# Routing on the Vector engine reworked: pruned top-16 pair candidates, index decoding split into its own trips, fewer waits and a shifted schedule in the row-gather stream

A Trainium2 kernel in raw Bass, reviewed for correctness before it was run.

## The reference

~~~python
import math
import jax, jax.numpy as jnp
from jax import lax
import numpy as np
D_MODEL = 1024
BATCH = 1
SEQ = 1024
DEPTH = 1
MIX_WIDTH = D_MODEL
SGU_WIDTH = MIX_WIDTH // 2
SGU_GROUPS = 8
SGU_GROUP_DIM = SGU_WIDTH // SGU_GROUPS
CHUNK = 128
DIFF_WIDTH = MIX_WIDTH - SGU_WIDTH
DIFF_HEADS = 4
DIFF_HEAD_DIM = DIFF_WIDTH // (2 * DIFF_HEADS)
DIFF_V_DIM = 2 * DIFF_HEAD_DIM
Q_BLOCK = 128
REL_BUCKETS = 32
REL_MAX_DIST = 128
PEER_HEADS = 8
PEER_N_KEYS = 128
PEER_EXPERTS = PEER_N_KEYS * PEER_N_KEYS
PEER_TOPK = 16
PEER_KEY_DIM = 256
PEER_HALF = PEER_KEY_DIM // 2
PEER_TOKEN_BLOCK = 128
IN_COLS = 2 * SGU_WIDTH + 3 * DIFF_WIDTH
N_ADA = 6
EPS = 1e-6
kernel_name = "hybrid_sgu_diffattn_peer_block"
def rms_norm(x, g):
    xf = x.astype(jnp.float32)
    y = xf * lax.rsqrt(jnp.mean(xf * xf, axis=-1, keepdims=True) + EPS)
    return (y * g.astype(jnp.float32)).astype(x.dtype)
def layer_norm(x, g, b):
    xf = x.astype(jnp.float32)
    mu = jnp.mean(xf, axis=-1, keepdims=True)
    var = jnp.mean(jnp.square(xf - mu), axis=-1, keepdims=True)
    y = (xf - mu) * lax.rsqrt(var + EPS)
    return (y * g.astype(jnp.float32) + b.astype(jnp.float32)).astype(x.dtype)
def rel_bucket(dist):
    n = jnp.maximum(dist, 0)
    max_exact = REL_BUCKETS // 2
    nf = jnp.maximum(n, 1).astype(jnp.float32)
    large = max_exact + (jnp.log(nf / max_exact) / math.log(REL_MAX_DIST / max_exact)
                         * (REL_BUCKETS - max_exact)).astype(jnp.int32)
    large = jnp.minimum(large, REL_BUCKETS - 1)
    return jnp.where(n < max_exact, n, large)
def spatial_gating(u, v, ln_g, ln_b, w_s, b_s):
    B, S, _ = v.shape
    v = layer_norm(v, ln_g, ln_b)
    nc = S // CHUNK
    vc = v.reshape(B, nc, CHUNK, SGU_GROUPS, SGU_GROUP_DIM)
    w = w_s * jnp.tril(jnp.ones((CHUNK, CHUNK), w_s.dtype))
    mixed = jnp.einsum('gts,bcsgd->bctgd', w, vc) + b_s.T[None, None, :, :, None]
    return u * mixed.reshape(B, S, SGU_WIDTH)
def diff_attention(q, k, v, rel_bias, lam, subln_g, lam_init):
    B, S = q.shape[:2]
    nq = S // Q_BLOCK
    scale = DIFF_HEAD_DIM ** -0.5
    qb = q.reshape(B, nq, Q_BLOCK, DIFF_HEADS, 2, DIFF_HEAD_DIM).transpose(1, 0, 2, 3, 4, 5)
    k_pos = jnp.arange(S)
    def block(args):
        q_blk, i = args
        q_pos = i * Q_BLOCK + jnp.arange(Q_BLOCK)
        dist = q_pos[:, None] - k_pos[None, :]
        bias = rel_bias[rel_bucket(dist)].astype(jnp.float32)
        logits = jnp.einsum('bqhcd,bkhcd->bhcqk', q_blk, k).astype(jnp.float32) * scale
        logits = logits + bias.transpose(2, 0, 1)[None, :, None]
        logits = jnp.where((dist >= 0)[None, None, None], logits, -jnp.inf)
        p = jax.nn.softmax(logits, axis=-1)
        attn = p[:, :, 0] - lam * p[:, :, 1]
        return jnp.einsum('bhqk,bkhe->bqhe', attn.astype(v.dtype), v)
    out = lax.map(block, (qb, jnp.arange(nq)))
    out = out.transpose(1, 0, 2, 3, 4).reshape(B, S, DIFF_HEADS, DIFF_V_DIM)
    out = rms_norm(out, subln_g) * (1.0 - lam_init)
    return out.reshape(B, S, DIFF_HEADS * DIFF_V_DIM)
def peer(h, w_query, sub_keys, expert_u, expert_v):
    B, S, D = h.shape
    T = B * S
    hf = h.reshape(T, D)
    q = (hf @ w_query).reshape(T, PEER_HEADS, 2, PEER_HALF)
    scores = jnp.einsum('thcd,hcnd->thcn', q, sub_keys).astype(jnp.float32)
    s1, i1 = lax.top_k(scores[:, :, 0], PEER_TOPK)
    s2, i2 = lax.top_k(scores[:, :, 1], PEER_TOPK)
    cand_s = (s1[..., :, None] + s2[..., None, :]).reshape(T, PEER_HEADS, PEER_TOPK * PEER_TOPK)
    cand_i = (i1[..., :, None] * PEER_N_KEYS + i2[..., None, :]).reshape(T, PEER_HEADS, PEER_TOPK * PEER_TOPK)
    top_s, pos = lax.top_k(cand_s, PEER_TOPK)
    idx = jnp.take_along_axis(cand_i, pos, axis=-1)
    gates = jax.nn.softmax(top_s, axis=-1).astype(h.dtype)
    nb = T // PEER_TOKEN_BLOCK
    def block(args):
        x_b, idx_b, g_b = args
        u = expert_u[idx_b]
        act = jax.nn.gelu(jnp.einsum('thkd,td->thk', u, x_b))
        vv = expert_v[idx_b]
        return jnp.einsum('thk,thkd->td', g_b * act, vv)
    out = lax.map(block, (hf.reshape(nb, PEER_TOKEN_BLOCK, D),
                          idx.reshape(nb, PEER_TOKEN_BLOCK, PEER_HEADS, PEER_TOPK),
                          gates.reshape(nb, PEER_TOKEN_BLOCK, PEER_HEADS, PEER_TOPK)))
    return out.reshape(B, S, D)
def setup_inputs(seed: int = 0) -> dict:
    key = jax.random.key(seed)
    ks = jax.random.split(key, 20)
    f32 = jnp.float32
    D = D_MODEL
    nrm = lambda k, shape, s: jax.random.normal(k, shape, f32) * s
    return {
        "x": nrm(ks[0], (BATCH, SEQ, D), 1.0),
        "c": nrm(ks[1], (BATCH, D), 1.0),
        "w_ada": nrm(ks[2], (DEPTH, D, N_ADA * D), 0.5 * D ** -0.5),
        "b_ada": nrm(ks[3], (DEPTH, N_ADA * D), 0.01),
        "norm_g": 1.0 + nrm(ks[4], (DEPTH, 4, D), 0.05),
        "w_in": nrm(ks[5], (DEPTH, D, IN_COLS), D ** -0.5),
        "sgu_ln_g": 1.0 + nrm(ks[6], (DEPTH, SGU_WIDTH), 0.05),
        "sgu_ln_b": nrm(ks[7], (DEPTH, SGU_WIDTH), 0.01),
        "sgu_w": nrm(ks[8], (DEPTH, SGU_GROUPS, CHUNK, CHUNK), CHUNK ** -0.5),
        "sgu_b": 1.0 + nrm(ks[9], (DEPTH, SGU_GROUPS, CHUNK), 0.1),
        "diff_lambda": nrm(ks[10], (DEPTH, 4, DIFF_HEAD_DIM), 0.1),
        "diff_subln_g": 1.0 + nrm(ks[11], (DEPTH, DIFF_V_DIM), 0.05),
        "rel_bias": nrm(ks[12], (REL_BUCKETS, DIFF_HEADS), 0.5),
        "w_out": nrm(ks[13], (DEPTH, MIX_WIDTH, D), MIX_WIDTH ** -0.5),
        "peer_w_query": nrm(ks[14], (DEPTH, D, PEER_HEADS * PEER_KEY_DIM), D ** -0.5),
        "peer_sub_keys": nrm(ks[15], (DEPTH, PEER_HEADS, 2, PEER_N_KEYS, PEER_HALF), PEER_HALF ** -0.5),
        "peer_u": nrm(ks[16], (DEPTH, PEER_EXPERTS, D), D ** -0.5),
        "peer_v": nrm(ks[17], (DEPTH, PEER_EXPERTS, D), D ** -0.5),
    }
def reference(x, c, w_ada, b_ada, norm_g, w_in, sgu_ln_g, sgu_ln_b, sgu_w, sgu_b,
              diff_lambda, diff_subln_g, rel_bias, w_out, peer_w_query, peer_sub_keys,
              peer_u, peer_v):
    B, S, D = x.shape
    for l in range(DEPTH):
        mod = (jax.nn.silu(c) @ w_ada[l] + b_ada[l]).reshape(B, N_ADA, D)
        shift1, scale1, gate1, shift2, scale2, gate2 = [mod[:, i, None, :] for i in range(N_ADA)]
        h = rms_norm(x, norm_g[l, 0]) * (1.0 + scale1) + shift1
        z = h @ w_in[l]
        zs = jax.nn.gelu(z[..., :2 * SGU_WIDTH])
        a_out = spatial_gating(zs[..., :SGU_WIDTH], zs[..., SGU_WIDTH:],
                               sgu_ln_g[l], sgu_ln_b[l], sgu_w[l], sgu_b[l])
        zd = z[..., 2 * SGU_WIDTH:]
        q = zd[..., :DIFF_WIDTH].reshape(B, S, DIFF_HEADS, 2, DIFF_HEAD_DIM)
        k = zd[..., DIFF_WIDTH:2 * DIFF_WIDTH].reshape(B, S, DIFF_HEADS, 2, DIFF_HEAD_DIM)
        v = zd[..., 2 * DIFF_WIDTH:].reshape(B, S, DIFF_HEADS, DIFF_V_DIM)
        lam_init = 0.8 - 0.6 * math.exp(-0.3 * l)
        lp = diff_lambda[l].astype(jnp.float32)
        lam = jnp.exp(jnp.sum(lp[0] * lp[1])) - jnp.exp(jnp.sum(lp[2] * lp[3])) + lam_init
        b_out = diff_attention(q, k, v, rel_bias, lam, diff_subln_g[l], lam_init)
        y = jnp.concatenate([a_out, b_out], axis=-1) @ w_out[l]
        x = x + gate1 * rms_norm(y, norm_g[l, 1])
        h = rms_norm(x, norm_g[l, 2]) * (1.0 + scale2) + shift2
        y = peer(h, peer_w_query[l], peer_sub_keys[l], peer_u[l], peer_v[l])
        x = x + gate2 * rms_norm(y, norm_g[l, 3])
    return x
_drawn_inputs = setup_inputs
def setup_inputs(seed=0):
    import zlib
    import numpy as np
    out = dict(_drawn_inputs(seed))
    spreads = {}
    factors = {'sgu_ln_b': 5.417}
    for name, (base, spread) in spreads.items():
        noise = np.random.default_rng([zlib.crc32(name.encode()), seed]).standard_normal(out[name].shape)
        drawn = base * np.exp(spread * noise) if base else spread * noise
        out[name] = __import__('jax').numpy.asarray(drawn.astype(out[name].dtype))
    for name, factor in factors.items():
        out[name] = (out[name] * factor).astype(out[name].dtype)
    return out
~~~

## The kernel before

This version passed the check below.

Parts that the change does not touch are left out, as marked.

~~~python
import math
import concourse.bass as bass
from concourse import mybir
from contextlib import ExitStack
import numpy as np
F32 = mybir.dt.float32
F32R = mybir.dt.float32r
U32 = mybir.dt.uint32
I32 = mybir.dt.int32
U16 = mybir.dt.uint16
ALU = mybir.AluOpType
ACT = mybir.ActivationFunctionType
AX = mybir.AxisListType
P = 128
D = 1024
DC = D // P
S = 1024
TT = S // P
HALF = 512
HEADS = 8
TOPK = 16
NKEY = 128
HC = 2 * HEADS
ETILES = NKEY
NQ = HC
LOWEST = -3.0e38
GT = 8
GBLK = 32
EPS = 1e-6
NG = 3
ND = TT - NG
T0 = NG * P
TD = ND * P
HD = TD // 2
NBUF = 6
PICKS = HEADS * TOPK
HEAD_STEPS = 3
GROUPS = ND * P // GT
LAG = 19
SETS = max(2, NG)
HELD = min(ND, 4) - (ND > 4)
class Rows:
    STEPS = 2 * NG * PICKS
    U_STEPS = NG * PICKS
    def __init__(self, nc, ctx, h_rows, u_rows, v_rows):
        sb = lambda n, s, d=F32: ctx.enter_context(nc.sbuf_tensor(n, s, d, side="right"))
        sem = lambda n: ctx.enter_context(nc.semaphore(n))
        self.h, self.u_rows, self.v_rows = h_rows, u_rows, v_rows
        self.buf = sb("fetched", [P, NBUF, D])
        self.at = sb("row_index", [P, NG, PICKS], U32)
        self.gate = sb("row_gate", [P, NG, PICKS])
        self.act = sb("row_act", [P, NG, PICKS])
        self.index_ready = sem("row_index_ready")
        self.fetched = [sem(f"fetched{i}") for i in range(NBUF)]
        self.consumed, self.gelu_done, self.coef_done = sem("row_consumed"), sem("row_gelu"), sem("row_coef")
# ... lines 56 to 58 left out
    def fetch(self, pool, nc, n):
        table, tile, k = self.step(n)
        if table == 0 and k % TOPK == 0:
            pool.wait_ge(self.index_ready, k // TOPK + 1)
        if n >= NBUF:
            pool.wait_ge(self.consumed, n - NBUF + 1)
        rows = (self.u_rows, self.v_rows)[table]
        nc.gpsimd.indirect_dma_start(self.buf[:, n % NBUF], None, rows,
                                     bass.IndirectOffsetOnAxis(ap=self.at[:, tile, k:k + 1], axis=0)).then_inc(self.fetched[n % NBUF], 16)
    def gelu(self, act, nc):
        act.wait_ge(self.consumed, self.U_STEPS)
        nc.scalar.activation(self.act[:], self.act[:], ACT.Gelu_apprx_tanh).then_inc(self.gelu_done, 1)
    def use(self, dve, nc, n, total=None):
        table, tile, k = self.step(n)
        if n == self.U_STEPS:
            dve.wait_ge(self.gelu_done, 1)
            nc.vector.tensor_tensor(self.act[:], self.act[:], self.gate[:], ALU.mult).then_inc(self.coef_done, 1)
            dve.wait_ge(self.coef_done, 1)
        dve.wait_ge(self.fetched[n % NBUF], 16 * (n // NBUF + 1))
        if n:
            dve.wait_ge(self.consumed, n)
        row, pick = self.buf[:, n % NBUF], self.act[:, tile, k:k + 1]
        if table == 0:
            nc.vector.tensor_tensor_reduce(out=row, in0=row, in1=self.h[:, tile], scale=1.0, scalar=0.0,
                                           op0=ALU.mult, op1=ALU.add, accum_out=pick).then_inc(self.consumed, 1)
        elif k == 0:
            nc.vector.tensor_scalar(total[:, tile], row, pick, None, ALU.mult).then_inc(self.consumed, 1)
        else:
            nc.vector.scalar_tensor_tensor(out=total[:, tile], in0=row, scalar=pick, in1=total[:, tile],
                                           op0=ALU.mult, op1=ALU.add).then_inc(self.consumed, 1)
def row_schedule():
    per_slot = [2] * 16 + [2, 3] * 32 + [4] * 16 + [3, 3, 4, 3] * 8
    done, steps, gelu_at = HEAD_STEPS * HEADS, [], None
    for e, want in enumerate(per_slot):
        if done < Rows.U_STEPS:
            want = min(want, Rows.U_STEPS - done)
        elif gelu_at is None:
            gelu_at, want = e, 0
        steps.append((done, done + want))
        done += want
    return steps, done, gelu_at
class Chain:
    def __init__(self, eng, sem):
        self.eng, self.sem, self.n = eng, sem, 0
    def done(self, ins):
        self.n += 1
        return ins.then_inc(self.sem, 1)
    def sync(self, back=0):
# ... lines 107 to 114 left out
def route_and_up(nc, h_hi, h_lo, stage, columns, ident, cols, keys_t, v_cols, v_in, a_in, g_raw, g_in, scores, act_d, gate_d, rows):
    with ExitStack() as ctx:
        sb = lambda n, s, d=F32: ctx.enter_context(nc.sbuf_tensor(n, s, d))
        sem = lambda n: ctx.enter_context(nc.semaphore(n))
        raw, c_hi, c_lo = columns.raw, columns.hi, columns.lo
        res = stage[:, 0:2 * S].rearrange("p (b t) -> p b t", b=2)
        sc_in = sb("sc_in", [P, 2, 2, NKEY])
        first_hot = sb("first_hot", [P, 2, GT, NKEY])
        distance = sb("key_distance", [P, GT, NKEY])
        second_gate = sb("second_gate", [P, 2, GT, NKEY])
        g_buf = sb("g_buf", [P, ETILES, GBLK])
        by_head = g_buf[:].rearrange("p j t -> p (j t)")
        keys = by_head[:, 0:HC * NKEY].rearrange("p (c n) -> p c n", c=HC)
        sc_out = by_head[:, HC * NKEY:2 * HC * NKEY].rearrange("p (c t n) -> p c t n", c=2, t=TT)
        iota = sb("iota", [P, NKEY])
        iota_i = sb("iota_i", [P, NKEY], I32)
        iota_k = sb("iota_k", [P, TOPK], U16)
        work = sb("work", [P, 2, NKEY])
        top = sb("top", [P, 2, SETS, TOPK])
        topi = sb("topi", [P, 2, SETS, TOPK], U16)
        cand = sb("cand", [P, SETS, TOPK, TOPK])
        cand2 = sb("cand2", [P, TOPK, TOPK])
        best = sb("best", [P, SETS, TOPK])
        pos = sb("pos", [P, SETS, TOPK], U16)
        pos2 = sb("pos2", [P, 2, SETS, TOPK], U16)
        pick = cand[:].rearrange("p i a b -> p (i a b)").bitcast(U16).rearrange("p (k a) -> p k a", a=TOPK)
        row_idx = sb("row_idx", [P, 2, SETS, TOPK])
        idx = sb("idx", [P, 2, PICKS])
        shifted = sb("shifted", [P, PICKS])
        expd = sb("expd", [P, HEADS, TOPK])
        esum = sb("esum", [P, NG * HEADS])
        einv = sb("einv", [P, NG * HEADS])
        rt = sb("rt", [P, 3, P])
        idx_t = sb("idx_t", [P, 2, P])
        gate_t = sb("gate_t", [P, P])
        minus_gate_t = sb("minus_gate_t", [P, P])
        ps_up = columns.ps
        ps_g = ctx.enter_context(nc.psum_tensor("ps_g", [P, 2, GT, NKEY], F32))
        ps_s = ps_g[:]
        keys_in = sem("keys_in")
        raw_in, hi_done, lo_done = columns.loaded, columns.hi_done, columns.lo_done
# ... lines 156 to 174 left out
        def _(sp):
# ... lines 176 to 188 left out
            for c in range(2):
                sp.wait_ge(sc_stored[c], 16 * HEADS)
            def next_scores(i):
                if i >= 2:
                    sp.wait_ge(head_read, NG * HEADS + i - 1)
                sp.dma_start(sc_in[:, i % 2], heads[NG * HEADS + i]).then_inc(sc_loaded[i % 2], 16)
            next_scores(0)
            next_scores(1)
# ... lines 197 to 214 left out
        def _(act):
# ... lines 216 to 235 left out
            def gates_copy(g):
                if g == 0:
                    for c in range(2):
                        act.wait_ge(sc_stored[c], 16 * HEADS)
                    act.wait_ge(head_read, NG * HEADS)
                elif g % 4 == 0:
                    act.wait_ge(g_stored, 16 * (g // 4))
# ... lines 243 to 268 left out
            for e in range(ETILES):
# ... lines 270 to 274 left out
                if e == 2:
                    act.wait_ge(tile_routed, 1)
                    nc.scalar.activation(rows.gate[:], rows.gate[:], ACT.Exp).then_inc(exp_done, 1)
                r = e // 16 - 1
                if e % 16 == 0 and 0 <= r < ND:
                    act.wait_ge(tile_routed, r + 2)
                    nc.scalar.activation(expd[:].rearrange("p h k -> p (h k)"), shifted[:], ACT.Exp).then_inc(exp_done, 1)
                if e == gelu_at:
                    rows.gelu(act, nc)
# ... lines 284 to 299 left out
        def _(pe):
# ... lines 301 to 328 left out
            with loop(nc, pe, 1, HEADS) as u:
                head(u, False)
            pe.wait_ge(sc_copied, 2 * HEADS)
            def turn(r, copied):
                pe.wait_ge(gates_done, r + 1)
# ... lines 334 to 337 left out
                mm.then_inc(turned, 1)
            def gates(g, b, after_turn=None):
                pe.wait_ge(p_ready, g + 1)
                pe.wait_ge(q_ready, g + 1)
# ... lines 342 to 373 left out
        def _(pool):
            nc.gpsimd.iota(iota_i[:], [[1, NKEY]], base=0, channel_multiplier=0).then_inc(consts, 1)
            pool.wait_ge(consts, 1)
            nc.gpsimd.tensor_copy(iota[:], iota_i[:]).then_inc(consts, 1)
            nc.gpsimd.tensor_copy(iota_k[:], iota_i[:, 0:TOPK]).then_inc(consts, 1)
            for n in range(in_up + NBUF):
                rows.fetch(pool, nc, n)
        @block.vector
        def _(dve):
            ch = Chain(dve, dve_step)
            def lo(n):
                dve.wait_ge(hi_done, n + 1)
                nc.vector.tensor_tensor(c_lo[:, n % 2], raw[:, n % 2], c_hi[:, n % 2].bitcast(F32), ALU.subtract).then_inc(lo_done, 1)
            def best_keys(sc, i):
                ch.sync()
                for r in range(2):
                    lo8 = slice(8 * r, 8 * r + 8)
                    src = [sc[c] if r == 0 else work[:, c] for c in range(2)]
                    for c in range(2):
                        if r == 1:
                            ch.sync(1)
                        ch.done(nc.vector.max(top[:, c, i, lo8], src[c]))
                    for c in range(2):
                        ch.sync(1)
                        ch.done(nc.vector.max_index(topi[:, c, i, lo8], top[:, c, i, lo8], src[c]))
                    if r == 0:
                        for c in range(2):
                            ch.done(nc.vector.match_replace(work[:, c], top[:, c, i, lo8], src[c], LOWEST))
                ch.sync()
                dve.sem_inc(head_read, 1)
            def best_pairs(n, idx_out, shifted_out):
                ch.done(nc.vector.tensor_tensor(cand[:, 0:n], top[:, 0, 0:n].unsqueeze(3).to_broadcast([P, n, TOPK, TOPK]),
                                                top[:, 1, 0:n].unsqueeze(2).to_broadcast([P, n, TOPK, TOPK]), ALU.add))
                ch.sync()
                flat2 = cand2[:].rearrange("p a b -> p (a b)")
                for i in range(n):
                    flat = cand[:, i].rearrange("p a b -> p (a b)")
                    ch.done(nc.vector.max(best[:, i, 0:8], flat))
                    ch.sync()
                    ch.done(nc.vector.max_index(pos[:, i, 0:8], best[:, i, 0:8], flat))
                    ch.done(nc.vector.match_replace(flat2, best[:, i, 0:8], flat, LOWEST))
                    ch.sync()
                    ch.done(nc.vector.max(best[:, i, 8:16], flat2))
                    ch.sync()
                    ch.done(nc.vector.max_index(pos[:, i, 8:16], best[:, i, 8:16], flat2))
                    ch.sync()
                ch.done(nc.vector.tensor_tensor(shifted_out, best[:, 0:n], best[:, 0:n, 0:1].to_broadcast([P, n, TOPK]), ALU.subtract))
                ch.done(nc.vector.tensor_scalar(pos2[:, 0, 0:n], pos[:, 0:n], 4, None, ALU.logical_shift_right))
                ch.done(nc.vector.tensor_scalar(pos2[:, 1, 0:n], pos[:, 0:n], 15, None, ALU.bitwise_and))
                ch.sync()
                m = n * TOPK
                for c in range(2):
                    at = pick[:, c * m:c * m + m]
                    ch.done(nc.vector.tensor_tensor(at, pos2[:, c, 0:n].rearrange("p i k -> p (i k)").unsqueeze(2).to_broadcast([P, m, TOPK]),
                                                    iota_k[:].unsqueeze(1).to_broadcast([P, m, TOPK]), ALU.is_equal))
                ch.sync()
                for c in range(2):
                    at = pick[:, c * m:c * m + m].rearrange("p (i k) a -> p i k a", k=TOPK)
                    ch.done(nc.vector.tensor_tensor(at, at, topi[:, c, 0:n].unsqueeze(2).to_broadcast([P, n, TOPK, TOPK]), ALU.mult))
                ch.sync()
                ch.done(nc.vector.tensor_reduce(idx_out, pick[:, 0:2 * m].rearrange("p (c i k) a -> p c i k a", c=2, k=TOPK), AX.X, ALU.add))
                ch.sync()
            dve.wait_ge(consts, 3)
            for u in range(HEADS):
                lo(2 * u + 2)
                dve.wait_ge(sc_copied, 2 * u + 2)
                for tile in range(NG):
                    best_keys([sc_out[:, c, tile] for c in range(2)], tile)
                    if tile == 0:
                        lo(2 * u + 3)
                if u == HEADS - 1:
                    lo(2 * u + 4)
                at = slice(u * TOPK, u * TOPK + TOPK)
                best_pairs(NG, row_idx[:, :, 0:NG], rows.gate[:, :, at])
                nc.vector.scalar_tensor_tensor(out=rows.at[:, :, at], in0=row_idx[:, 1, 0:NG], scalar=float(NKEY), in1=row_idx[:, 0, 0:NG],
                                               op0=ALU.mult, op1=ALU.add).then_inc(rows.index_ready, 1)
                dve.wait_ge(rows.index_ready, u + 1)
                for n in range(HEAD_STEPS * u, HEAD_STEPS * u + HEAD_STEPS):
                    rows.use(dve, nc, n)
                ch.reset()
            dve.sem_inc(tile_routed, 1)
            def normalise(out, e, count):
                ch.done(nc.vector.tensor_reduce(esum[:, 0:count], e, AX.X, ALU.add))
                ch.sync()
                ch.done(nc.vector.reciprocal(einv[:, 0:count], esum[:, 0:count]))
                ch.sync()
                ch.done(nc.vector.tensor_tensor(out, e, einv[:, 0:count].unsqueeze(2).to_broadcast([P, count, TOPK]), ALU.mult))
                ch.sync()
            def finish_gates(r):
                dve.wait_ge(exp_done, r + 2)
                if r >= 1:
                    dve.wait_ge(turned, r)
                ch.done(nc.vector.tensor_copy(rt[:, 0:2], idx[:]))
# ... lines 467 to 478 left out
            def first_hots(g):
                if g >= 2:
                    dve.wait_ge(g_done, g - 1)
                t0 = GT * (g % 16)
                nc.vector.tensor_tensor(first_hot[:, g % 2], iota[:].unsqueeze(1).to_broadcast([P, GT, NKEY]),
                                        idx_t[:, 0, t0:t0 + GT].unsqueeze(2).to_broadcast([P, GT, NKEY]), ALU.is_equal).then_inc(q_ready, 1)
            for e in range(ETILES):
                if e >= 2 and e + NQ + 1 <= last_n:
                    lo(e + NQ + 1)
                r = e // 16 - 1
                if e % 16 == LAG - 17 and 0 <= r < ND:
                    copy_turned(r)
                if 0 <= e - LAG + 1 < GROUPS:
                    first_hots(e - LAG + 1)
                if e // 16 < ND:
                    if e % 2 == 0:
                        i = e // 2
                        dve.wait_ge(sc_loaded[i % 2], 16 * (i // 2 + 1))
                        best_keys([sc_in[:, i % 2, c] for c in range(2)], i % 2)
                    elif e % 4 == 3:
                        pair = slice(e % 16 // 4 * 2 * TOPK, e % 16 // 4 * 2 * TOPK + 2 * TOPK)
                        best_pairs(2, idx[:, :, pair].rearrange("p c (i k) -> p c i k", i=2),
                                   shifted[:, pair].rearrange("p (i k) -> p i k", i=2))
                    if e % 16 == 15:
                        dve.sem_inc(tile_routed, 1)
                if e % 16 == 0 and 0 <= r < ND:
                    finish_gates(r)
                for n in range(*steps[e]):
                    rows.use(dve, nc, n)
                if e == 4:
                    dve.wait_ge(exp_done, 1)
                    gates = rows.gate[:].rearrange("p g (h k) -> p (g h) k", k=TOPK)
                    normalise(gates, gates, NG * HEADS)
                if e % 4 == 3:
                    ch.reset()
GROUP = 4
NGROUP = ETILES // GROUP
def gate_parts(gate_d, m):
    n = TD // GBLK // GROUP
    for i in range(GROUP):
        b = slice(n * i, n * i + n)
        yield b, gate_d[b, :, bass.ds(GROUP * m, GROUP), :].rearrange("b p j t -> p b (j t)")
def down_and_finish(nc, stage, act_d, gate_d, v_cols, v_in, a_in, g_raw, g_in, x_mid, gain, out, rows):
    with ExitStack() as ctx:
        sb = lambda n, s, d=F32: ctx.enter_context(nc.sbuf_tensor(n, s, d))
        sem = lambda n: ctx.enter_context(nc.semaphore(n))
# ... lines 525 to 538 left out
        ps = ctx.enter_context(nc.psum_tensor("ps_y", [P, 4, 2, HALF], F32))
# ... lines 540 to 599 left out
        def _(act):
            def split(m, p, j):
# ... lines 602 to 607 left out
                nc.scalar.activation(c_hi[:, p, j], a_raw[:, b], ACT.Copy).then_inc(coef_hi, 1)
            def two(w):
                for p in range(2):
                    for j in range(GROUP):
# ... lines 612 to 675 left out
        def _(dve):
            nc.vector.memset(eps[:], EPS).then_inc(eps_ready, 1)
            def add(m, i):
                d = HELD + i
                dve.wait_ge(turn_mm, turns * m + i + 1)
                if m == 0:
                    nc.vector.tensor_copy(acc[:, d], flat(d)).then_inc(turn_added, 1)
                    return
                dve.wait_ge(turn_added, turns * (m - 1) + i + 1)
                nc.vector.tensor_tensor(acc[:, d], flat(d), acc[:, d], ALU.add).then_inc(turn_added, 1)
            def use(n):
                rows.use(dve, nc, n, row_sum)
            def product(m, p, j, i=None):
                b = j % 2
                e = GROUP * m + j
# ... lines 691 to 697 left out
                dve.wait_ge(vhi_done, e + 1)
                nc.vector.tensor_tensor(v_lo[:, p, j], v_raw[:, b], v_hi[:, p, j].bitcast(F32), ALU.subtract).then_inc(vlo_done, 1)
                if i is not None:
                    use(i + 1)
                dve.wait_ge(coef_hi, e + 1)
                nc.vector.tensor_tensor(c_lo[:, p, j], a_raw[:, b], c_hi[:, p, j].bitcast(F32), ALU.subtract).then_inc(coef_lo, 1)
            for j in range(GROUP):
                product(0, 0, j)
# ... lines 706 to 718 left out
            for i, t in enumerate(final):
# ... lines 720 to 734 left out
                nc.vector.scalar_tensor_tensor(out=result(t), in0=gained[:, i % 2], scalar=rr[:, t:t + 1], in1=x_rows[:, i % 2],
                                               op0=ALU.mult, op1=ALU.add).then_inc(out_ready, 1)
        @block.gpsimd
        def _(pool):
            for n in range(in_up + NBUF, Rows.STEPS):
                rows.fetch(pool, nc, n)
COLW = 256
HEADS_A = 4
DH = 64
VD = 128
NADA = 6
NW = 4
NL = 3
LAM_INIT = 0.8 - 0.6 * math.exp(-0.3 * 0)
RB = 32
RLEN = 3 * P - 1
SGU_G = 8
SW = 512
class Weights:
    def __init__(self, nc, ctx, w_in, stage):
        sb = lambda n, d=F32: ctx.enter_context(nc.sbuf_tensor(n, [P, 2, DC, COLW], d))
        sem = lambda n: ctx.enter_context(nc.semaphore(n))
# ... lines 757 to 768 left out
    def split_lo(self, nc, dve, g):
        dve.wait_ge(self.hi_done, g + 1)
        nc.vector.tensor_tensor(self.lo[:, g % 2], self.raw[:, g % 2], self.hi[:, g % 2].bitcast(F32), ALU.subtract).then_inc(self.lo_done, 1)
class Columns:
    def __init__(self, nc, ctx, stage):
        sem = lambda n: ctx.enter_context(nc.semaphore(n))
        self.raw = stage[:, 2 * D:4 * D].rearrange("p (b k n) -> p b k n", b=2, k=DC)
        self.hi, self.lo = (ctx.enter_context(nc.sbuf_tensor(n, [P, 2, DC, P], F32R)) for n in ("col_hi", "col_lo"))
        self.loaded = [sem("col_in0"), sem("col_in1")]
        self.hi_done, self.lo_done = sem("col_hi_done"), sem("col_lo_done")
        self.ps = ctx.enter_context(nc.psum_tensor("ps_up", [P, 2, 2, HALF], F32))
def modulate_and_norm(nc, x, c_col, w_ada, b_ada, g_col, ident, ones, c_silu, x_t, mod_cols, gain1, gain2, w, z_t, z_n):
    with ExitStack() as ctx:
        sb = lambda n, s, d=F32: ctx.enter_context(nc.sbuf_tensor(n, s, d))
        sems = []
        def sem(n):
            sems.append(ctx.enter_context(nc.semaphore("f1_" + n)))
# ... lines 786 to 797 left out
        ps_m = ctx.enter_context(nc.psum_tensor("ps_m", [P, 2, HALF], F32))
        ps_c = ctx.enter_context(nc.psum_tensor("ps_c", [P, DC, P], F32))
        ps_x = ctx.enter_context(nc.psum_tensor("ps_x", [P, 2, DC, P], F32))
# ... lines 801 to 808 left out
        def _(sp):
            sp.dma_start(craw[:], c_col).then_inc(c_in, 16)
            for n in range(2 * DC):
# ... lines 812 to 814 left out
                if n == NW:
                    sp.dma_start(bias.rearrange("p a b -> p (a b)"), b_ada[0:1, 0:2 * D].to_broadcast([P, 2 * D])).then_inc(b_in, 16)
                    sp.dma_start(gcol[:], g_col).then_inc(g_in, 16)
            sp.wait_ge(sq_done, TT)
# ... lines 819 to 879 left out
        def _(dve):
            nc.vector.memset(ones[:], 1.0).then_inc(ready, 1)
            nc.vector.memset(eps[:], EPS).then_inc(ready, 1)
            dve.wait_ge(silu_done, 1)
            nc.vector.tensor_copy(c_wide[:], c_silu[:].unsqueeze(2).to_broadcast([P, DC, P])).then_inc(wide_done, 1)
            def scale_rows(t):
                dve.wait_ge(rt_done, t + 1)
                nc.vector.reciprocal(inv[:, t:t + 1], root[:, t:t + 1]).then_inc(inv_done, 1)
                dve.wait_ge(inv_done, t + 1)
                nc.vector.tensor_scalar(xs[:, t], xs[:, t], inv[:, t:t + 1], None, ALU.mult).then_inc(scaled, 1)
            for i in range(2):
                for t in range(TT // 2 * i, TT // 2 * (i + 1)):
# ... lines 892 to 896 left out
                dve.wait_ge(b_in, 16)
                nc.vector.tensor_tensor(modb[i][:], ps_m[:].rearrange("p a b -> p (a b)"), bias[:, i], ALU.add).then_inc(mod_done, 1)
            dve.wait_ge(cols_mm, 2)
            dve.wait_ge(g_in, 16)
            nc.vector.scalar_tensor_tensor(out=mod_cols[:, 0], in0=ps_c[:, :, 0], scalar=1.0, in1=gcol[:, 0],
                                           op0=ALU.add, op1=ALU.mult).then_inc(cols_done, 1)
            w.split_lo(nc, dve, 0)
    return sems
def affine_cols(nc, dve, out, src, scale, shift, step, before):
    nc.vector.tensor_tensor(out, src, scale.unsqueeze(2).to_broadcast([P, DC, P]), ALU.mult).then_inc(step, 1)
    dve.wait_ge(step, before + 1)
    nc.vector.tensor_tensor(out, out, shift.unsqueeze(2).to_broadcast([P, DC, P]), ALU.add).then_inc(step, 1)
def in_project(nc, w, w_ada, b_ada, norm_g, g_col, ident, ones, c_silu, x_t, mod_cols, gain1, gain2, h_hi, h_lo, z_t, z_n, sgu_ln, spent):
    with ExitStack() as ctx:
        sb = lambda n, s, d=F32: ctx.enter_context(nc.sbuf_tensor(n, s, d))
        sem = lambda n: ctx.enter_context(nc.semaphore("f2_" + n))
        NG = 10
        ROWS = 4
# ... lines 915 to 921 left out
        ps = ctx.enter_context(nc.psum_tensor("ps_z", [P, 2, 2, HALF], F32))
        ps_m = ctx.enter_context(nc.psum_tensor("ps_m2", [P, 2, HALF], F32))
        ps_c = ctx.enter_context(nc.psum_tensor("ps_c2", [P, DC, P], F32))
# ... lines 925 to 936 left out
        def _(sp):
# ... lines 938 to 943 left out
            def rows(r):
                if r in (1, 2):
                    sp.wait_ge(mod_done, r + 1)
                sp.dma_start(bias_at[r], b_ada[0:1, (2 + r) * D:(3 + r) * D].to_broadcast([P, D])).then_inc(bias_in, 16)
                if r < 2:
                    sp.dma_start(norm_gain, norm_g[2 * r + 1:2 * r + 2, :].to_broadcast([P, D])).then_inc(gain_in, 16)
            first, second = range(NW), range(NW, DC)
            w.load(sp, 1)
# ... lines 952 to 969 left out
            for i in range(2):
                sp.dma_start(ln_rows[:, i], sgu_ln[i:i + 1].to_broadcast([P, SW])).then_inc(ln_ld, 16)
            for g in range(7, NG):
                w.load(sp, g)
# ... lines 974 to 1058 left out
        def _(dve):
            dve.sem_inc(mod_done, 1)
            def h_lo_part(k):
                dve.wait_ge(h_hid, k + 1)
                nc.vector.tensor_tensor(h_lo[:, k], x_t[:, k], h_hi[:, k].bitcast(F32), ALU.subtract).then_inc(h_lod, 1)
            for k in range(DC):
                nc.vector.tensor_scalar(x_t[:, k], x_t[:, k], mod_cols[:, 0, k:k + 1], mod_cols[:, 1, k:k + 1],
                                        ALU.mult, ALU.add).then_inc(h_full, 1)
                if k:
                    h_lo_part(k - 1)
            h_lo_part(DC - 1)
            w.split_lo(nc, dve, 1)
            def row(r):
                dst = part[r % 2]
                for k in range(DC):
                    n = DC * r + k
                    dve.wait_ge(w_ld[n % NW], 16 * (n // NW + 1))
                    if k == 0:
                        if r >= 2:
                            dve.wait_ge(mod_mm, r - 1)
                        nc.vector.tensor_scalar(dst, chunk[n % NW], c_silu[:, 0:1], None, ALU.mult).then_inc(sliced, 1)
                    else:
                        dve.wait_ge(sliced, n)
                        nc.vector.scalar_tensor_tensor(out=dst, in0=chunk[n % NW], scalar=c_silu[:, k:k + 1], in1=dst,
                                                       op0=ALU.mult, op1=ALU.add).then_inc(sliced, 1)
            def finish(r):
                dve.wait_ge(mod_mm, r + 1)
                dve.wait_ge(bias_in, 16 * (r + 1) if r < 2 else 16 * ROWS)
                gain = (gain1, gain2)[r][:] if r < 2 else bias_at[r]
                nc.vector.tensor_tensor(gain, ps_m[:].rearrange("p a b -> p (a b)"), bias_at[r], ALU.add).then_inc(summed, 1)
                if r < 2:
                    dve.wait_ge(summed, r + 1)
# ... lines 1091 to 1106 left out
            nc.vector.scalar_tensor_tensor(out=mod_cols[:, 2], in0=ps_c[:, :, 0], scalar=1.0, in1=gcol[:, 2],
                                           op0=ALU.add, op1=ALU.mult).then_inc(cols_done, 1)
            w.split_lo(nc, dve, 8)
            w.split_lo(nc, dve, 9)
# ... lines 1111 to 1130 left out
def mix(nc, z_t, z_n, stage, sgu_wt, sgu_b, lam_p, subln_col, rel_bias, bucket_hot, tbl_d, ident, cat_hi, cat_lo, w_out, wo_ld):
    with ExitStack() as ctx:
        sb = lambda n, s, d=F32: ctx.enter_context(nc.sbuf_tensor(n, s, d))
        sem = lambda n: ctx.enter_context(nc.semaphore("mx_" + n))
# ... lines 1135 to 1162 left out
        ps_l = ctx.enter_context(nc.psum_tensor("ps_l", [P, 4, HALF], F32))
        ps_t = ctx.enter_context(nc.psum_tensor("ps_t", [P, TT, P], F32))
        ps_o = ctx.enter_context(nc.psum_tensor("ps_o", [P, 2, HALF], F32))
# ... lines 1166 to 1177 left out
        PAIR = 2 * TT
        rising = list(range(1, TT, 2))
        ORDER = [(a, i) for i in rising + [i - 1 for i in rising[::-1]] for a in range(2)]
        FAR = [0]
# ... lines 1182 to 1185 left out
        def _(sp):
            sp.dma_start(rb[:], rel_bias).then_inc(small_ld, 16)
            sp.dma_start(hot[:], bucket_hot).then_inc(small_ld, 16)
            sp.dma_start(lam[:].rearrange("p a b -> p (a b)"), lam_p.to_broadcast([P, 4 * DH])).then_inc(small_ld, 16)
            sp.dma_start(sg[:], subln_col).then_inc(small_ld, 16)
            sp.dma_start(wt, sgu_wt).then_inc(w_ld, 16)
# ... lines 1192 to 1348 left out
        def _(dve):
            ch = Chain(dve, step)
            nc.vector.memset(eps[:], EPS).then_inc(ready, 1)
            dve.wait_ge(small_ld, 64)
            nc.vector.tensor_copy(rbb[:], rb[:].unsqueeze(2).to_broadcast([RB, HEADS_A, P])).then_inc(ready, 1)
            ch.done(nc.vector.tensor_tensor(lamw[:], lam[:, 0:4:2], lam[:, 1:4:2], ALU.mult))
            ch.sync()
            nc.vector.tensor_reduce(lamd[:], lamw[:], AX.X, ALU.add).then_inc(ready, 1)
            nc.vector.tensor_scalar(sgs[:], sg[:], 1.0 - LAM_INIT, None, ALU.mult).then_inc(ready, 1)
            dve.wait_ge(lam_exp, 1)
            ch.done(nc.vector.scalar_tensor_tensor(out=neglam[:], in0=lame[:, 1:2], scalar=-LAM_INIT, in1=lame[:, 0:1],
# ... lines 1360 to 1363 left out
            def mixed(c):
                a = att[:, c % 2, 0:SW].rearrange("p (g t) -> p g t", g=4)
                dve.wait_ge(mix_mm, c + 1)
                if c >= 2:
                    dve.wait_ge(sgu_lo, c - 1)
                nc.vector.tensor_tensor(a, ps_l[:, c % 2, 0:SW].rearrange("p (g t) -> p g t", g=4), bt[:], ALU.add).then_inc(mix_b, 1)
                dve.wait_ge(mix_b, c + 1)
                nc.vector.tensor_tensor(a, a, z_t[:, 0:4, c * P:c * P + P], ALU.mult).then_inc(mix_u, 1)
            def mixed_lo(c):
                a = att[:, c % 2, 0:SW].rearrange("p (g t) -> p g t", g=4)
                dve.wait_ge(sgu_hi, c + 1)
                nc.vector.tensor_tensor(cat_lo[:, 0:4, c * P:c * P + P], a, cat_hi[:, 0:4, c * P:c * P + P].bitcast(F32),
                                        ALU.subtract).then_inc(sgu_lo, 1)
            mixed(0)
            for c in range(1, TT):
# ... lines 1379 to 1385 left out
            def near(w, m):
# ... lines 1387 to 1391 left out
                bias = tb[:, bass.ds(2 * w + ORDER[m][0], 1), 2 * P - width:2 * P].to_broadcast([P, 2, width])
                nc.vector.tensor_tensor(logit[:, m % NL, :, k0:k0 + width], ps_near[:, :, 0:width], bias, ALU.add).then_inc(near_done, 1)
            def maximum(w, m):
                g = PAIR * w + m
# ... lines 1396 to 1400 left out
                ch.sync()
                nc.vector.tensor_scalar(nmax[:, m % 2], mx[:, m % 2], -1.0, None, ALU.mult).then_inc(max_done, 1)
            def combine(w, m):
                g = PAIR * w + m
# ... lines 1405 to 1416 left out
                nc.vector.scalar_tensor_tensor(out=att[:, b, 0:n], in0=logit[:, m % NL, 1, 0:n], scalar=fac[:, b:b + 1],
                                               in1=logit[:, m % NL, 0, 0:n], op0=ALU.mult, op1=ALU.add).then_inc(comb_done, 1)
            def output(w, m):
                dve.wait_ge(o_mm, PAIR * w + m + 1)
# ... lines 1421 to 1425 left out
            with loop(nc, dve, 0, HEADS_A // 2) as w:
                nc.vector.tensor_scalar(pair_qk[:, 0:2], z_t[:, bass.ds(4 + 2 * w, 2)], DH ** -0.5, None, ALU.mult).then_inc(pair_ready, 1)
                nc.vector.tensor_copy(far_pair[:], far[:, bass.ds(2 * w, 2)]).then_inc(pair_ready, 1)
                for m in range(2):
# ... lines 1430 to 1445 left out
            def normed(t):
                o = o_all[:, t].rearrange("p (h n) -> p h n", h=HEADS_A)
                nc.vector.tensor_tensor(o, o, oin[:, t].unsqueeze(2).to_broadcast([P, HEADS_A, VD]), ALU.mult).then_inc(o_ready, 1)
            normed(0)
            normed(1)
            for t in range(TT):
# ... lines 1452 to 1454 left out
                nc.vector.scalar_tensor_tensor(out=cat_lo[:, 4:8, t * P:t * P + P],
                                               in0=ps_l[:, t % 2, 0:SW].rearrange("p (g t) -> p g t", g=4), scalar=sgs[:],
                                               in1=cat_hi[:, 4:8, t * P:t * P + P].bitcast(F32),
                                               op0=ALU.mult, op1=ALU.subtract).then_inc(o_lo, 1)
def out_project_and_norm(nc, x, w_out, h_hi, h_lo, mod_cols, gain1, ident, stage, wo_ld, cols, columns, x_mid, h_rows):
    with ExitStack() as ctx:
        sb = lambda n, s, d=F32: ctx.enter_context(nc.sbuf_tensor(n, s, d))
        sem = lambda n: ctx.enter_context(nc.semaphore("op_" + n))
# ... lines 1463 to 1473 left out
        ps_x = ctx.enter_context(nc.psum_tensor("ps_xo", [P, 2, DC, P], F32))
# ... lines 1475 to 1590 left out
        def _(dve):
            nc.vector.memset(eps[:], EPS).then_inc(ready, 1)
            for k in range(DC):
                dve.wait_ge(w_hid, k + 1)
                nc.vector.tensor_tensor(w_lo[:, k], raw[:, k % 2], w_hi[:, k].bitcast(F32), ALU.subtract).then_inc(w_lod, 1)
            def residual(t):
                b = t % 2
# ... lines 1598 to 1607 left out
                dve.wait_ge(x_ld[b], 16 * (t // 2 + 1))
                nc.vector.tensor_tensor(xm[:, b], xm[:, b], xt[:, b], ALU.add).then_inc(x_new, 1)
            def scaled(t):
                b = t % 2
# ... lines 1612 to 1639 left out
def layout(d):
    L = {}
# ... lines 1642 to 1670 left out
def build(nc, t, scratch="Internal"):
    dram = lambda n, s: nc.dram_tensor(n, s, F32, kind=scratch).ap()
# ... lines 1673 to 1677 left out
    with ExitStack() as ctx:
        sb = lambda n, s, d=F32: ctx.enter_context(nc.sbuf_tensor(n, s, d))
        v_in = [ctx.enter_context(nc.semaphore(n)) for n in ("v_in0", "v_in1")]
        a_in = [ctx.enter_context(nc.semaphore(n)) for n in ("a_in0", "a_in1")]
        gain2 = sb("gain2", [P, D])
        stage = sb("stage", [P, 4 * D])
        with ExitStack() as inner:
            sb = lambda n, s, d=F32: inner.enter_context(nc.sbuf_tensor(n, s, d))
# ... lines 1686 to 1690 left out
            wo_ld = [inner.enter_context(nc.semaphore(n)) for n in ("w_out_in0", "w_out_in1")]
            with nc.sbuf_tensor("z_t", [P, 12, S], F32) as z_t, nc.sbuf_tensor("z_n", [P, TT, 2 * SW], F32) as z_n:
                with ExitStack() as first:
                    ones, c_silu = (first.enter_context(nc.sbuf_tensor(n, s, F32)) for n, s in (("ones_f", [P, P]), ("c_silu", [P, DC])))
# ... lines 1695 to 1704 left out
            h_rows_gates = ctx.enter_context(nc.sbuf_tensor("h_rows_then_gates", [P, max(NG * D, g_size)], F32, side="right"))
            h_rows = h_rows_gates[:, 0:NG * D].rearrange("p (g d) -> p g d", g=NG)
            out_project_and_norm(nc, t["x"], t["w_out"], h_hi, h_lo, mod_cols, gain1, ident, stage, wo_ld, t["cols"], columns, x_mid, h_rows)
            g_first = ctx.enter_context(nc.sbuf_tensor("g_raw", [P, g_size], F32, side="right"))
            g_raw = [g[:, 0:g_size].rearrange("p (b j t) -> p b j t", j=GROUP, t=GBLK) for g in (g_first, h_rows_gates)]
            g_in = [ctx.enter_context(nc.semaphore(n)) for n in ("g_in0", "g_in1")]
# ... lines 1711 to 1713 left out
def kernel(**inputs):
# ... lines 1715 to 1718 left out
    t = {k: nc.dram_tensor(k, v.shape, mybir.dt.from_np(v.dtype), kind="ExternalInput").ap() for k, v in arrays.items()}
    t["out"] = nc.dram_tensor("out", (S, D), F32, kind="ExternalOutput").ap()
# ... lines 1721 to 1724 left out
~~~

## The change

The change shortens the Vector engine's critical path in the routing and up-projection phase. Pair selection searches 102 candidates instead of 256, because a pair (a, b) can reach the top 16 only when (a+1)(b+1) ≤ 16, and a short integer decode restores the original position code. Decoding moves to a later trip with four rotating key sets, so `LAG` and `finish_gates` move by one trip. Row dot products no longer wait for the previous one, and the first head does no row steps because its gathers have only just been issued.

~~~diff
--- before.py
+++ after.py
@@ -33,12 +33,14 @@
 TD = ND * P
 HD = TD // 2
 NBUF = 6
 PICKS = HEADS * TOPK
-HEAD_STEPS = 3
+HEAD_STEPS = (0, 3, 3, 3, 3, 3, 3, 3)
 GROUPS = ND * P // GT
-LAG = 19
-SETS = max(2, NG)
+LAG = 20
+SETS = 4
+FULL = 5
+NCAND = FULL * TOPK + 2 * (TOPK - FULL)
 HELD = min(ND, 4) - (ND > 4)
 class Rows:
     STEPS = 2 * NG * PICKS
     U_STEPS = NG * PICKS
@@ -74,9 +76,9 @@
             dve.wait_ge(self.gelu_done, 1)
             nc.vector.tensor_tensor(self.act[:], self.act[:], self.gate[:], ALU.mult).then_inc(self.coef_done, 1)
             dve.wait_ge(self.coef_done, 1)
         dve.wait_ge(self.fetched[n % NBUF], 16 * (n // NBUF + 1))
-        if n:
+        if table == 1:
             dve.wait_ge(self.consumed, n)
         row, pick = self.buf[:, n % NBUF], self.act[:, tile, k:k + 1]
         if table == 0:
             nc.vector.tensor_tensor_reduce(out=row, in0=row, in1=self.h[:, tile], scale=1.0, scalar=0.0,
@@ -87,9 +89,9 @@
             nc.vector.scalar_tensor_tensor(out=total[:, tile], in0=row, scalar=pick, in1=total[:, tile],
                                            op0=ALU.mult, op1=ALU.add).then_inc(self.consumed, 1)
 def row_schedule():
     per_slot = [2] * 16 + [2, 3] * 32 + [4] * 16 + [3, 3, 4, 3] * 8
-    done, steps, gelu_at = HEAD_STEPS * HEADS, [], None
+    done, steps, gelu_at = sum(HEAD_STEPS), [], None
     for e, want in enumerate(per_slot):
         if done < Rows.U_STEPS:
             want = min(want, Rows.U_STEPS - done)
         elif gelu_at is None:
@@ -131,14 +133,15 @@
         iota_k = sb("iota_k", [P, TOPK], U16)
         work = sb("work", [P, 2, NKEY])
         top = sb("top", [P, 2, SETS, TOPK])
         topi = sb("topi", [P, 2, SETS, TOPK], U16)
-        cand = sb("cand", [P, SETS, TOPK, TOPK])
-        cand2 = sb("cand2", [P, TOPK, TOPK])
+        cand = sb("cand", [P, NG, NCAND])
+        cand2 = sb("cand2", [P, NCAND])
         best = sb("best", [P, SETS, TOPK])
         pos = sb("pos", [P, SETS, TOPK], U16)
         pos2 = sb("pos2", [P, 2, SETS, TOPK], U16)
-        pick = cand[:].rearrange("p i a b -> p (i a b)").bitcast(U16).rearrange("p (k a) -> p k a", a=TOPK)
+        below = sb("below", [P, SETS, TOPK], U16)
+        pick = sb("pick", [P, 2 * NG * TOPK, TOPK], U16)
         row_idx = sb("row_idx", [P, 2, SETS, TOPK])
         idx = sb("idx", [P, 2, PICKS])
         shifted = sb("shifted", [P, PICKS])
         expd = sb("expd", [P, HEADS, TOPK])
@@ -400,37 +403,51 @@
                         for c in range(2):
                             ch.done(nc.vector.match_replace(work[:, c], top[:, c, i, lo8], src[c], LOWEST))
                 ch.sync()
                 dve.sem_inc(head_read, 1)
-            def best_pairs(n, idx_out, shifted_out):
-                ch.done(nc.vector.tensor_tensor(cand[:, 0:n], top[:, 0, 0:n].unsqueeze(3).to_broadcast([P, n, TOPK, TOPK]),
-                                                top[:, 1, 0:n].unsqueeze(2).to_broadcast([P, n, TOPK, TOPK]), ALU.add))
-                ch.sync()
-                flat2 = cand2[:].rearrange("p a b -> p (a b)")
-                for i in range(n):
-                    flat = cand[:, i].rearrange("p a b -> p (a b)")
+            def best_pairs(i0, n, shifted_out):
+                sets = slice(i0, i0 + n)
+                whole = cand[:, 0:n, 0:FULL * TOPK].rearrange("p i (a b) -> p i a b", b=TOPK)
+                two = cand[:, 0:n, FULL * TOPK:NCAND].rearrange("p i (a b) -> p i a b", b=2)
+                ch.done(nc.vector.tensor_tensor(whole, top[:, 0, sets, 0:FULL].unsqueeze(3).to_broadcast([P, n, FULL, TOPK]),
+                                                top[:, 1, sets].unsqueeze(2).to_broadcast([P, n, FULL, TOPK]), ALU.add))
+                ch.done(nc.vector.tensor_tensor(two, top[:, 0, sets, FULL:TOPK].unsqueeze(3).to_broadcast([P, n, TOPK - FULL, 2]),
+                                                top[:, 1, sets, 0:2].unsqueeze(2).to_broadcast([P, n, TOPK - FULL, 2]), ALU.add))
+                ch.sync()
+                for k in range(n):
+                    i, flat = i0 + k, cand[:, k]
                     ch.done(nc.vector.max(best[:, i, 0:8], flat))
                     ch.sync()
                     ch.done(nc.vector.max_index(pos[:, i, 0:8], best[:, i, 0:8], flat))
-                    ch.done(nc.vector.match_replace(flat2, best[:, i, 0:8], flat, LOWEST))
+                    ch.done(nc.vector.match_replace(cand2[:], best[:, i, 0:8], flat, LOWEST))
                     ch.sync()
-                    ch.done(nc.vector.max(best[:, i, 8:16], flat2))
+                    ch.done(nc.vector.max(best[:, i, 8:16], cand2[:]))
                     ch.sync()
-                    ch.done(nc.vector.max_index(pos[:, i, 8:16], best[:, i, 8:16], flat2))
+                    ch.done(nc.vector.max_index(pos[:, i, 8:16], best[:, i, 8:16], cand2[:]))
                     ch.sync()
-                ch.done(nc.vector.tensor_tensor(shifted_out, best[:, 0:n], best[:, 0:n, 0:1].to_broadcast([P, n, TOPK]), ALU.subtract))
-                ch.done(nc.vector.tensor_scalar(pos2[:, 0, 0:n], pos[:, 0:n], 4, None, ALU.logical_shift_right))
-                ch.done(nc.vector.tensor_scalar(pos2[:, 1, 0:n], pos[:, 0:n], 15, None, ALU.bitwise_and))
+                ch.done(nc.vector.tensor_tensor(shifted_out, best[:, sets], best[:, sets, 0:1].to_broadcast([P, n, TOPK]), ALU.subtract))
+            def decode(i0, n, idx_out):
+                sets = slice(i0, i0 + n)
+                ch.sync()
+                ch.done(nc.vector.tensor_scalar(below[:, sets], pos[:, sets], FULL * TOPK, 0, ALU.subtract, ALU.max))
+                ch.sync()
+                ch.done(nc.vector.tensor_scalar(below[:, sets], below[:, sets], 1, None, ALU.logical_shift_right))
+                ch.sync()
+                ch.done(nc.vector.scalar_tensor_tensor(out=pos[:, sets], in0=below[:, sets], scalar=float(TOPK - 2), in1=pos[:, sets],
+                                                       op0=ALU.mult, op1=ALU.add))
+                ch.sync()
+                ch.done(nc.vector.tensor_scalar(pos2[:, 0, sets], pos[:, sets], 4, None, ALU.logical_shift_right))
+                ch.done(nc.vector.tensor_scalar(pos2[:, 1, sets], pos[:, sets], 15, None, ALU.bitwise_and))
                 ch.sync()
                 m = n * TOPK
                 for c in range(2):
                     at = pick[:, c * m:c * m + m]
-                    ch.done(nc.vector.tensor_tensor(at, pos2[:, c, 0:n].rearrange("p i k -> p (i k)").unsqueeze(2).to_broadcast([P, m, TOPK]),
+                    ch.done(nc.vector.tensor_tensor(at, pos2[:, c, sets].rearrange("p i k -> p (i k)").unsqueeze(2).to_broadcast([P, m, TOPK]),
                                                     iota_k[:].unsqueeze(1).to_broadcast([P, m, TOPK]), ALU.is_equal))
                 ch.sync()
                 for c in range(2):
                     at = pick[:, c * m:c * m + m].rearrange("p (i k) a -> p i k a", k=TOPK)
-                    ch.done(nc.vector.tensor_tensor(at, at, topi[:, c, 0:n].unsqueeze(2).to_broadcast([P, n, TOPK, TOPK]), ALU.mult))
+                    ch.done(nc.vector.tensor_tensor(at, at, topi[:, c, sets].unsqueeze(2).to_broadcast([P, n, TOPK, TOPK]), ALU.mult))
                 ch.sync()
                 ch.done(nc.vector.tensor_reduce(idx_out, pick[:, 0:2 * m].rearrange("p (c i k) a -> p c i k a", c=2, k=TOPK), AX.X, ALU.add))
                 ch.sync()
             dve.wait_ge(consts, 3)
@@ -443,13 +460,14 @@
                         lo(2 * u + 3)
                 if u == HEADS - 1:
                     lo(2 * u + 4)
                 at = slice(u * TOPK, u * TOPK + TOPK)
-                best_pairs(NG, row_idx[:, :, 0:NG], rows.gate[:, :, at])
+                best_pairs(0, NG, rows.gate[:, :, at])
+                decode(0, NG, row_idx[:, :, 0:NG])
                 nc.vector.scalar_tensor_tensor(out=rows.at[:, :, at], in0=row_idx[:, 1, 0:NG], scalar=float(NKEY), in1=row_idx[:, 0, 0:NG],
                                                op0=ALU.mult, op1=ALU.add).then_inc(rows.index_ready, 1)
                 dve.wait_ge(rows.index_ready, u + 1)
-                for n in range(HEAD_STEPS * u, HEAD_STEPS * u + HEAD_STEPS):
+                for n in range(sum(HEAD_STEPS[:u]), sum(HEAD_STEPS[:u + 1])):
                     rows.use(dve, nc, n)
                 ch.reset()
             dve.sem_inc(tile_routed, 1)
             def normalise(out, e, count):
@@ -490,19 +508,23 @@
                     copy_turned(r)
                 if 0 <= e - LAG + 1 < GROUPS:
                     first_hots(e - LAG + 1)
                 if e // 16 < ND:
+                    i = e // 2
                     if e % 2 == 0:
-                        i = e // 2
                         dve.wait_ge(sc_loaded[i % 2], 16 * (i // 2 + 1))
-                        best_keys([sc_in[:, i % 2, c] for c in range(2)], i % 2)
+                        best_keys([sc_in[:, i % 2, c] for c in range(2)], i % SETS)
                     elif e % 4 == 3:
-                        pair = slice(e % 16 // 4 * 2 * TOPK, e % 16 // 4 * 2 * TOPK + 2 * TOPK)
-                        best_pairs(2, idx[:, :, pair].rearrange("p c (i k) -> p c i k", i=2),
-                                   shifted[:, pair].rearrange("p (i k) -> p i k", i=2))
+                        pair = slice((i - 1) % HEADS * TOPK, (i % HEADS + 1) * TOPK)
+                        best_pairs((i - 1) % SETS, 2, shifted[:, pair].rearrange("p (i k) -> p i k", i=2))
                     if e % 16 == 15:
+                        ch.sync()
                         dve.sem_inc(tile_routed, 1)
-                if e % 16 == 0 and 0 <= r < ND:
+                if e % 4 == 1 and 5 <= e <= 16 * ND + 1:
+                    i = (e - 5) // 2
+                    pair = slice(i % HEADS * TOPK, (i % HEADS + 2) * TOPK)
+                    decode(i % SETS, 2, idx[:, :, pair].rearrange("p c (i k) -> p c i k", i=2))
+                if e % 16 == 1 and 0 <= r < ND:
                     finish_gates(r)
                 for n in range(*steps[e]):
                     rows.use(dve, nc, n)
                 if e == 4:
~~~

## The check

The check is the build for the chip, then a run in the instruction-level simulator with its race detector on. The run must end, and the outputs must be finite and agree with the reference within bounds. The ways it can end:

A. it passes
B. a data race: two accesses to the same memory (SBUF, PSUM or DRAM) that nothing orders, a PSUM bank conflict among them
C. a semaphore race: a wait that different increments can meet, or an increment or clear that is not ordered with a wait and can change what the wait sees
D. deadlock or hang: instructions wait on each other for ever, whether the build finds the cycle, the simulator stops, or the run times out
E. NaN or inf turns up in an output or on the way
F. wrong values: finite, but they differ from the reference by more than the check allows
G. a read of memory that was never written or still holds another tile's data, or an access out of bounds
H. the build refuses the kernel: no space, an operand or instruction that the hardware rules do not allow, or a check of the builder such as low-precision accumulation
I. the chip stops the program with an error

## The review, before the run

**Pruning and decode: safe.** For a ≥ 5, (a+1)(b+1) ≤ 16 leaves b ≤ 1, so `NCAND` = 80 + 22 = 102 covers every possible winner. Candidate order stays lexicographic.
- For p ≥ 80 with q = p − 80, `below` becomes q>>1. Then p + 14·(q>>1) = 80 + 16·(q>>1) + (q&1), the old code.
- `subtract` then `max` with 0 runs in fp32 internally, per the Trainium skill's VectorE page, so the negative intermediate is clamped before the U16 write.
- The shift is a separate instruction.

**Shapes: safe.** `whole` is [P,n,5,16] and `two` is [P,n,11,2]. `cand` holds NG = 3 sets and n ≤ 3. `pick` needs 2·3·16 = 96 rows and has them.

**Set rotation: safe.** `best_keys` fills set i%4 at even e. Pairs form at e = 3, 7, …; decodes run at e = 5, 9, …, 81, which is 20 decodes for 40 sets. Set 0 is decoded at e=5 and rewritten at e=8.

**idx, shifted, expd: safe.**
- The last decode of tile 0 is at e=17, just before `finish_gates(0)`. The next `idx` write is at e=21.
- ACT reads `shifted` after `tile_routed`, now preceded by `ch.sync()`. The next write at e=19 follows the `exp_done` wait at e=17.
- `copy_turned` (e=19) still precedes `first_hots(0)` in the same trip.

**Dropped `consumed` wait: safe.** Table-0 steps write distinct `act` cells and distinct `buf` slots. Slot reuse passes through fetch's `wait_ge(self.consumed, n - NBUF + 1)` and then `fetched`. Existing code such as `ch.sync(1)` already relies on in-order Vector increments.

**Doubtful: `ch.reset()`.** `best_pairs` now ends with an unsynced `shifted_out`. At e%16 = 3, 7, 11 only `ch.reset()` follows. This is sound if reset waits before clearing, but its body is not shown.

**Doubtful: PE turn position.** `finish_gates` moved to trip 17, whose `lo(34)` depends on up tile 16 through column double-buffering. The turn must come after that tile. This holds if it is tied to `LAG`, as `copy_turned` is.

**SBUF.** The candidate, pick and set buffers grow by about 1.2 KB per partition. A tally of the visible tensors with an assumed `gain1` is close to 208 KiB but appears to fit.

**Least trusted: the row-step total.** `per_slot` sums to 32 + 160 + 64 + 104 = 360.
- Before, 24 + 360 = 384 = `U_STEPS` exactly. Every u-table step finished in the up phase, and `gelu_at` came out `None`.
- Now `sum(HEAD_STEPS)` = 21 and `in_up` = 381. `per_slot` was not compensated, so steps 381–383 spill into `down_and_finish`.

Three things depend on that boundary:
1. `gelu` does `act.wait_ge(self.consumed, self.U_STEPS)`. Since `gelu_at` is `None`, the call sits in unseen code, either after the up loop or early in the down phase. At the end of the up phase `consumed` stops at 381, so ACT waits for 384. DVE can supply the rest only after `product(0, 0, j)`, which waits on ACT's `vhi_done`. That is a cycle.
2. `g_raw[1]` aliases `h_rows_gates`, which the spilled steps still read as `self.h`. An unguarded load races. A guard on `consumed` placed in the up phase would hang.
3. The down phase places uses inside `product` (`use(i + 1)`), and how many it places in all is not shown. It now needs 387. Three steps never used would leave `consumed` short of 768 or drop terms from the row sum.

The tail `[3, 3, 4, 3] * 8` looks tuned to land exactly on 384. That suggests surrounding code relies on it, and no visible line handles a remainder.

Chances: A 33%, B 12%, C 5%, D 38%, E 1%, F 5%, G 1%, H 4%, I 1%.

Forecast: D

## The result

The version deadlocked.

~~~text
DeadlockException: Deadlock detected!
simulate(): machine quiescent with 28 timeline(s) still parked — deadlock:
  core 0 I-16028: parked on SemWait { wait: SyncWait { sync_type: semaphore, id: 238, ant_name: Some("row_consumed"), wait_mode: sem_ge_imm, wait_value: Some(384), wait_reg: None }, receive_overhead_ns: 0 }
  core 0 I-16308: parked on SemWait { wait: SyncWait { sync_type: semaphore, id: 238, ant_name: Some("row_consumed"), wait_mode: sem_ge_imm, wait_value: Some(384), wait_reg: None }, receive_overhead_ns: 8 }
  core 0 I-16310: parked on DeviceAcquire { device: Engine { engine: Activation, component: WAIT_STAGE }, role: OTHER, parts: DeviceParts { mask: 65535, mode: 0 } }
  core 0 I-16312: parked on DeviceAcquire { device: Engine { engine: Activation, component: WAIT_STAGE }, role: OTHER, parts: DeviceParts { mask: 65535, mode: 0 } }
  core 0 I-16314: parked on DeviceAcquire { device: Engine { engine: Activation, component: WAIT_STAGE }, role: OTHER, parts: DeviceParts { mask: 65535, mode: 0 } }
  core 0 I-16316: parked on DeviceAcquire { device: Engine { engine: Activation, component: WAIT_STAGE }, role: OTHER, parts: DeviceParts { mask: 65535, mode: 0 } }
  core 0 I-16318: parked on DeviceAcquire { device: Engine { engine: Activation, component: WAIT_STAGE }, role: OTHER, parts: DeviceParts { mask: 65535, mode: 0 } }
  core 0 I-16320: parked on DeviceAcquire { device: Engine { engine: Activation, component: WAIT_STAGE }, role: OTHER, parts: DeviceParts { mask: 65535, mode: 0 } }
  core 0 I-16322: parked on DeviceAcquire { device: Engine { engine: Activation, component: WAIT_STAGE }, role: OTHER, parts: DeviceParts { mask: 65535, mode: 0 } }
  core 0 I-16324: parked on DeviceAcquire { device: Engine { engine: Activation, component: WAIT_STAGE }, role: OTHER, parts: DeviceParts { mask: 65535, mode: 0 } }
  core 0 I-16332: parked on DeviceAcquire { device: Engine { engine: Activation, component: ISSUE_QUEUE }, role: OTHER, parts: DeviceParts { mask: 65535, mode: 0 } }
  core 0 I-16477: parked on SemWait { wait: SyncWait { sync_type: semaphore, id: 127, ant_name: Some("coef_lo_done"), wait_mode: sem_ge_imm, wait_value: Some(1), wait_reg: None }, receive_overhead_ns: 12 }
  core 0 I-17014: parked on SemWait { wait: SyncWait { sync_type: semaphore, id: 126, ant_name: Some("vhi_done"), wait_mode: sem_ge_imm, wait_value: Some(1), wait_reg: None }, receive_overhead_ns: 7 }
  core 0 I-17016: parked on DeviceAcquire { device: Engine { engine: DVE, component: 
~~~

## The repair

A later version passed the same check. Against the failing version:

~~~diff
--- before.py
+++ after.py
@@ -83,19 +83,19 @@
         if table == 0:
             nc.vector.tensor_tensor_reduce(out=row, in0=row, in1=self.h[:, tile], scale=1.0, scalar=0.0,
                                            op0=ALU.mult, op1=ALU.add, accum_out=pick).then_inc(self.consumed, 1)
         elif k == 0:
             nc.vector.tensor_scalar(total[:, tile], row, pick, None, ALU.mult).then_inc(self.consumed, 1)
         else:
             nc.vector.scalar_tensor_tensor(out=total[:, tile], in0=row, scalar=pick, in1=total[:, tile],
                                            op0=ALU.mult, op1=ALU.add).then_inc(self.consumed, 1)
 def row_schedule():
-    per_slot = [2] * 16 + [2, 3] * 32 + [4] * 16 + [3, 3, 4, 3] * 8
+    per_slot = [2] * 16 + [2, 3, 2, 3, 2, 3, 3, 3] * 8 + [4] * 16 + [3, 3, 4, 3] * 8
     done, steps, gelu_at = sum(HEAD_STEPS), [], None
     for e, want in enumerate(per_slot):
         if done < Rows.U_STEPS:
             want = min(want, Rows.U_STEPS - done)
         elif gelu_at is None:
             gelu_at, want = e, 0
         steps.append((done, done + want))
         done += want
     return steps, done, gelu_at
~~~

## Why

**The arithmetic.** `row_schedule` starts its count at the steps done in the head loop, then adds the entries of `per_slot`. Those are 16·2 = 32, 32·(2+3) = 160, 16·4 = 64 and 8·(3+3+4+3) = 104, which makes 360. The goal is `U_STEPS = NG * PICKS` = 3·128 = 384.

Before the change the count started at `HEAD_STEPS * HEADS` = 24, and 24 + 360 = 384 exactly. The change set `HEAD_STEPS = (0, 3, 3, 3, 3, 3, 3, 3)` and starts at `sum(HEAD_STEPS)` = 21, with `per_slot` left alone. The up phase now ends at 381. The cap `min(want, Rows.U_STEPS - done)` can only lower a trip's count, so nothing made up the three missing steps.

**The cycle.** Each `use` increments `consumed` once, so the semaphore stands at 381 when the Vector engine leaves the up phase. `gelu_at` is `None` in both versions, because `done` never reaches 384 before an entry is processed. The printed call under `if e == gelu_at` is therefore never made, and the gelu must be issued at a place that is left out.

Wherever that is, it begins with `act.wait_ge(self.consumed, self.U_STEPS)`, a wait for 384. The message shows `row_consumed` waits with value 384, and Activation-engine instructions queued behind.

After a memset, the Vector engine's first printed work in the down phase is `product(0, 0, j)`. For j = 0, e = 4·0 + 0 = 0, so `dve.wait_ge(vhi_done, e + 1)` waits for 1. I-17014 is parked on `vhi_done` with that value, and a DVE device acquire follows it. These calls pass no `i`, so `use(i + 1)` is not reached before that wait.

The Activation code that raises `vhi_done` is left out, but the parked instructions fit this order: the Activation engine meets the wait for 384 before that work. The Vector engine meets the wait on `vhi_done` before the steps that would raise `consumed` from 381 to 384. Each holds what the other needs. I-16477, waiting on `coef_lo_done`, is downstream: the `c_lo` subtraction that increments `coef_lo` comes after the same `vhi_done` wait.

**The repair.** It changes one line: `[2, 3] * 32` becomes `[2, 3, 2, 3, 2, 3, 3, 3] * 8`. The same 64 trips now carry 168 steps instead of 160, so the raw total is 21 + 368 = 389, and the cap, followed by the branch that sets `want` to 0, stops it at 384.

Counting it out:
- The total is 285 after trip 95 and 376 after trip 123.
- It reaches 379 at trip 124 and 382 at trip 125.
- At trip 126 the cap turns 4 into 2, giving 384.
- Trip 127 finds `done` equal to `U_STEPS`, so `gelu_at` becomes 127.

The Activation engine's wait for 384 now sits in the up loop, and the Vector engine satisfies it at trip 126 without entering the down phase. This is a cure: the missing increments are issued.

The repair leaves the other changed lines alone: the 102 candidates, `decode`, the four sets, `LAG`, the later `finish_gates` and the dropped `consumed` wait. That version passed, so none of them caused this failure.

**Not settled.** Two waits for 384 are printed. One fits the gelu; the owner of the other is not shown. A guard on the load into `g_raw[1]`, which reuses `h_rows_gates`, is a possibility. The message does not print the value of `row_consumed`; 381 is counted from the code. Whether the down phase would have used steps 381 to 383 correctly is unknown, since the run stopped first.

## On a chip

A chip would very likely hang too, because the semaphore values come from the program and not from simulator timing. This rests on the code and on the Trainium skill's "Debugging Trainium Hangs" page, which lists unsatisfiable semaphore waits as a cause of kernel hangs; no chip run is shown.

## The review in hindsight

The review was right, and the deciding step was adding up the schedule: "`per_slot` sums to 32 + 160 + 64 + 104 = 360", then "Now `sum(HEAD_STEPS)` = 21 and `in_up` = 381. `per_slot` was not compensated". It then compared the total with the fixed wait in `gelu` and followed the Vector engine to `product(0, 0, j)` and `vhi_done`. That is the wait the message shows.

One flaw is the weight given to a pass, 33% against 38%. The printed lines already narrowed it. `gelu_at` is `None` both before and after, so the gelu sits outside the up loop's call. Its threshold is the constant 384. The opening `product` calls pass no `i`, so they skip the printed `use(i + 1)`, which in any case stands after the `vhi_done` wait. A gelu placed on the Activation engine ahead of the `v_hi` work could not have passed; a later place, in code not printed, was what remained for a pass.

The doubts about `ch.reset()`, the PE turn and SBUF space were closed, as far as this check goes, by the repaired version, which kept those lines and passed.

## What to carry to other kernels

When a change alters how many steps one part of a schedule takes, add the whole schedule up again and compare it with every constant that a semaphore wait uses. A cap such as `min(want, total - done)` guards against too many steps, not against too few. Then check which engine meets the threshold wait, and whether the engine that owes the remaining increments must first wait for that same engine. A total that lands exactly on the threshold has no slack, so a small cut anywhere upstream can leave the wait short.
